# A change to a kernel

A Trainium2 kernel in raw Bass. Each change is traced through the code before it is run; then its result is given, and at the end why.

## The inputs

From the reference program:

~~~python
D_MODEL = 1024
BATCH = 1
SEQ = 512
DEPTH = 2
D_FF = 2816
N_MOD = 9
SSD_INNER = 1024
SSD_HEADDIM = 64
SSD_HEADS = SSD_INNER // SSD_HEADDIM
SSD_GROUPS = 2
SSD_STATE = 128
SSD_CONV = 5
SSD_CHUNK = 128
CONV_CH = SSD_INNER + 2 * SSD_GROUPS * SSD_STATE
MLA_HEADS = 8
QK_NOPE = 128
QK_ROPE = 64
V_DIM = 128
Q_LORA = 512
KV_LORA = 256
ATTN_WIDTH = MLA_HEADS * V_DIM
Q_BLOCK = 128
ROPE_THETA = 10000.0
IN_SPLITS = (SSD_INNER, CONV_CH, 2 * SSD_HEADS, Q_LORA, KV_LORA + QK_ROPE)
IN_COLS = sum(IN_SPLITS)
MIX_WIDTH = SSD_INNER + ATTN_WIDTH
EPS = 1e-6
kernel_name = 'hybrid_ssd_mla_macaron_encoder'
~~~

The reference program's inputs, by name, type and shape:

~~~text
x: float32 [1, 512, 1024]
c: float32 [1, 1024]
positions: int32 [1, 512]
ada_w: float32 [2, 1024, 9216]
ada_b: float32 [2, 9216]
norm_g: float32 [2, 3, 1024]
ffn_w_gate: float32 [2, 2, 1024, 2816]
ffn_w_up: float32 [2, 2, 1024, 2816]
ffn_w_down: float32 [2, 2, 2816, 1024]
w_in: float32 [2, 1024, 3424]
conv_w: float32 [2, 5, 1536]
conv_b: float32 [2, 1536]
dt_bias: float32 [2, 2, 16]
a_log: float32 [2, 2, 16]
d_skip: float32 [2, 16]
ssd_norm_g: float32 [2, 1024]
q_norm_g: float32 [2, 512]
w_q_b: float32 [2, 512, 1536]
kv_norm_g: float32 [2, 256]
w_kv_b: float32 [2, 256, 2048]
attn_norm_g: float32 [2, 1024]
w_out: float32 [2, 2048, 1024]
final_norm_g: float32 [1024]
~~~

## The kernel

This version passes the check below. Parts that the changes do not touch are left out, as marked.

~~~python
from contextlib import ExitStack
import numpy as np
import concourse.bass as bass
from concourse import mybir
F32 = mybir.dt.float32
F32R = mybir.dt.float32r
I32 = mybir.dt.int32
ACT = mybir.ActivationFunctionType
ALU = mybir.AluOpType
AXX = mybir.AxisListType.X
P = 128
DEPTH = 2
SEQ = 512
DM = 1024
DFF = 2816
KC = DM // P
FC = DFF // P
TC = SEQ // P
HEADS = 16
HD = 64
GRP = 2
NST = 128
KSZ = 5
CCH = (DM + 2 * GRP * NST) // P
MH = 8
NOPE, ROPE, VD = 128, 64, 128
QL, KVL = 512, 256
QC, KVC = QL // P, KVL // P
EPS = 1e-6
SOFT = 4 * TC
ATT_SCALE = float(NOPE + ROPE) ** -0.5
THETA = 10000.0
ITEM = 8 * P
UP_ITEMS = 2 * FC
DN_PER = 3
DN_ITEMS = KC * DN_PER
MX_ITEMS = 1 + CCH + 8 + QC + KVC + 1 + KC + 2 * 5 + KC
FF_ITEMS = UP_ITEMS + DN_ITEMS
NI = 2 * FF_ITEMS + MX_ITEMS
assert NI % 2 == 0 and FF_ITEMS % 2 == 0
TR = [0, 1] + list(range(4, CCH))
I_DT, I_CONV, I_Z = 0, 1, 1 + CCH
I_QA = I_Z + 8
I_KV = I_QA + QC
I_KR = I_KV + KVC
I_OS = I_KR + 1
I_MLA = I_OS + KC
I_OA = I_MLA + 10
P_CW = 0
P_CB = P_CW + CCH * KSZ
P_NG = P_CB + CCH
P_SG = P_NG + 3 * KC
P_QG = P_SG + KC
P_KG = P_QG + QC
P_AG = P_KG + KVC
P_AB = P_AG + KC
P_DB = P_AB + 72
P_AL = P_DB + 2 * HEADS
P_DS = P_AL + 2 * HEADS
NPAR = P_DS + HEADS
DVE_STEPS = 179
ADA_Q = 24
PRO_ANGLES = 12
TWO_PI = 2 * np.pi
C1 = 6.28125
C2 = float(np.array([np.array([TWO_PI - C1], np.float32).view(np.int32)[0] & -4096], np.int32).view(np.float32)[0])
C3 = float(TWO_PI - C1 - C2)
ROUND = 1.5 * 2.0 ** 23
PI_IN = 3.1415925
class Signal:
    def __init__(self, sem, per, first=0):
        self.sem, self.per, self.first = sem, per, first
    def at(self, layer, n):
        return layer * self.per + (self.first + n)
class Chain:
    def __init__(self, eng, sig, layer):
        self.eng, self.sig, self.layer, self.n = eng, sig, layer, 0
    def __call__(self, ins):
        ins.then_inc(self.sig.sem, 1)
        self.n += 1
        self.eng.wait_ge(self.sig.sem, self.sig.at(self.layer, self.n))
def build_trunk(nc, xT, cT, pos, invf, consts, params, finalg, w_up, w_dn, w_mx, w_ada, out):
# ... lines 83 to 85 left out
    def at(name, shape, dt, off):
        return nc.alloc_sbuf_tensor_at(name, shape, dt, offset=off)
    def sb(name, shape, dt=F32):
        size = 4
        for d in shape[1:]:
            size *= d
        off = top[0]
        top[0] += -(-size // 32) * 32
        return at(name, shape, dt, off)
    x = sb("x_res", [P, KC, SEQ])
    H0 = top[0]
    hH = sb("h_hi", [P, KC, SEQ], F32R)
    hL = sb("h_lo", [P, KC, SEQ], F32R)
# ... lines 99 to 105 left out
    par = sb("par", [P, NPAR])
# ... lines 107 to 118 left out
    K = 1024
# ... lines 120 to 129 left out
    dec = at("decay", [P, 2, HEADS, P], F32, R0 + 46 * K)
    cbuf = at("conv_acc", [P, 2, SEQ], F32, R0 + 46 * K)
    xs = at("x_feat", [P, 2, SEQ], F32, R0 + 50 * K)
    xdt = at("x_dt", [P, 2, DM], F32, R0 + 62 * K)
    xw = at("x_w", [P, DM], F32, R0 + 70 * K)
    yb = at("y_buf", [P, DM], F32, R0 + 74 * K)
# ... lines 136 to 139 left out
    yt = at("y_feat", [P, 4, P], F32, R0 + 86 * K)
    small = at("ssd_small", [P, 8, P], F32, R0 + 88 * K)
    dtt, adt, sxr, sab, sp1, sp2, uu, sea = (small[:, i, :] for i in range(8))
# ... lines 143 to 146 left out
    cfm = at("c_feat", [P, GRP, SEQ], F32, A0 + 20 * K)
    csT = at("cs_rows", [HEADS, 2, SEQ], F32, R0 + 62 * K)
    dtf = at("dt_feat", [2 * HEADS, SEQ], F32, R0 + 62 * K)
    yt2 = at("y_part", [P, DM], F32, R0 + 94 * K + 512)
# ... lines 151 to 181 left out
    ps = ctx.enter_context(nc.psum_tensor("banks", [P, 8, SEQ], F32))
    cs_dram = nc.dram_tensor("cs_rows_dram", (2, HEADS, SEQ), F32, kind="Internal").ap()
    def sem(name, per=0, first=0):
        return Signal(ctx.enter_context(nc.semaphore(name)), per, first)
    go = sem("go")
    passed = {e: sem(f"passed_{e}") for e in ("gp", "dve", "pe")}
# ... lines 188 to 236 left out
    st_up = sem("state_done", 6)
    cb_mm = sem("cb_mm", 1)
    cb_ok = sem("cb_masked_done", 1)
    r_land = [sem(f"rows_land{d}", 16 * TC) for d in range(2)]
    d_dif = sem("dif_done", 2 * TC)
    d_ex = sem("decay_exp", 2 * TC)
    m_ok = sem("m_done", 2 * TC)
    skip_x = sem("skip_x_done", TC)
    x_dt = sem("x_dt_done", 2 * TC)
    yd_mm = sem("ydiag_mm", TC)
    y_raw = sem("y_gated", TC)
    y_sq = sem("y_sq", 2 * TC)
    y_ms = sem("y_ms", TC)
    y_rs = sem("y_rs", TC)
    y_nm = sem("y_normed", 2 * TC)
    y_tr = sem("y_transposed", 2 * TC)
    y_f = sem("y_feat_done", 2 * TC)
    y_hi = sem("y_hi_done", 2 * TC)
    y_lo = sem("y_lo_done", 2 * TC)
# ... lines 256 to 296 left out
    def rows(ap):
        return ap.rearrange("a p n -> p (a n)")
    def per_head(tile, d, c):
        col = (d * TC + c) * HEADS
        return tile[:, col:col + HEADS].unsqueeze(2).to_broadcast([P, HEADS, HD])
    def heads(t):
        return t.rearrange("p (h n) -> p h n", n=HD)
    @block.sync
    def _(sp):
        sp.dma_start(cin[:, :], cT).then_inc(c_land.sem, 16)
        sp.dma_start(cst[:, :, :], consts).then_inc(pos_land.sem, 16)
        def ada_piece(group, k, m, wait):
            sp.wait_ge(ada_done.sem, wait)
            sp.wait_ge(go.sem, 1)
            src = w_ada[bass.ds(group * ADA_Q + (k * 3 + m), 1), :, :]
            sp.dma_start(ada_in[:, m, :], rows(src)).then_inc(ada_land[m].sem, 16)
        for k in range(KC):
            for m in range(3):
                if k > 1:
                    sp.wait_ge(ada_done.sem, 3 + 3 * (k - 2) + m + 1)
                dst, land = (pro_in, pro_land) if k % 2 else (ada_in, ada_land)
                sp.dma_start(dst[:, m, :], w_ada[k * 3 + m, :, :]).then_inc(land[m].sem, 16)
            if k == 0:
                sp.dma_start(x[:, :, :], xT).then_inc(x_land.sem, 16)
            if k == 1:
                sp.dma_start(posi[:, :], pos.to_broadcast([P, SEQ])).then_inc(pos_land.sem, 16)
                sp.dma_start(invs[:, :], invf).then_inc(pos_land.sem, 16)
                sp.dma_start(fing[:, :], finalg).then_inc(pos_land.sem, 16)
        with sp.Fori(0, DEPTH) as l:
            sp.wait_ge(x_new.sem, x_new.at(l, 0))
            sp.wait_ge(go.sem, 1)
            sp.dma_start(par[:, :], rows(params[bass.ds(l, 1), :, :])).then_inc(par_land.sem, 16)
            def item(n, src):
                sp.wait_ge(w_lo.sem, w_lo.at(l, n - 1))
                sp.wait_ge(go.sem, 1)
                slot = n % 2 if isinstance(n, int) else item.slot
                sp.dma_start(raw[slot][:, :], rows(src)).then_inc(w_land[slot].sem, 16)
            def ffn(j, first):
                up = l * (2 * UP_ITEMS) + j * UP_ITEMS
                dn = l * (2 * DN_ITEMS) + j * DN_ITEMS
                def up_items(i):
                    for q in range(4):
                        item.slot = q % 2
                        item(i * 4 + (first + q), w_up[bass.ds(up + i * 4 + q, 1), :, :])
# ... lines 341 to 367 left out
    def _(gp):
        gp.sem_inc(go.sem, 1)
        gp.sem_inc(w_lo.sem, 2)
        gp.memset(acc[:, :, :], 0.0).then_inc(acc_zero.sem, 1)
        gp.wait_ge(x_land.sem, 16)
        gp.tensor_tensor(sqs[:, :], x[:, 0, :], x[:, 0, :], ALU.mult).then_inc(sq_add.sem, 2)
        for c in range(1, KC):
            gp.wait_ge(sq_add.sem, c + 1)
            gp.tensor_tensor(ms[:, :], x[:, c, :], x[:, c, :], ALU.mult).then_inc(x_sq.sem, 1)
            gp.wait_ge(x_sq.sem, c)
            gp.tensor_tensor(sqs[:, :], sqs[:, :], ms[:, :], ALU.add).then_inc(sq_add.sem, 1)
        with gp.Fori(0, DEPTH) as l:
            def lo(n, slot):
                gp.wait_ge(w_hi.sem, w_hi.at(l, n + 1))
                gp.tensor_tensor(wL[slot][:, :], raw[slot][:, :], wH[slot][:, :],
                                 ALU.subtract).then_inc(w_lo.sem, 1)
            def zero(n_mod, n_x):
                gp.wait_ge(mod_sum.sem, mod_sum.at(l, n_mod))
                if n_x is not None:
                    gp.wait_ge(x_new.sem, x_new.at(l, n_x))
                gp.sem_inc(passed["gp"].sem, 1)
                gp.memset(acc[:, :, :], 0.0).then_inc(acc_zero.sem, 1)
            def ffn(j, first):
                lo(first, 0)
# ... lines 392 to 408 left out
            with gp.Fori(1, (I_QA + 5) // 2) as i:
                for q in range(2):
                    lo(i * 2 + (f + q), q)
            def wait(sig, n):
                gp.wait_ge(sig.sem, sig.at(l, n))
            def skip(c):
                gain = par[:, P_DS:P_DS + HEADS].unsqueeze(2).to_broadcast([P, HEADS, HD])
                gp.tensor_tensor(heads(xw[:, :]), heads(xtok[:, c, :]), gain,
                                 ALU.mult).then_inc(skip_x.sem, 1)
            wait(st_mm, 6)
            skip(0)
            lo(f + I_QA + 5, (I_QA + 5) % 2)
            lo(f + I_QA + 6, (I_QA + 6) % 2)
            for c in range(1, TC):
                wait(yd_mm, c)
                skip(c)
                for d in range(2):
                    gp.tensor_tensor(heads(xdt[:, d, :]), heads(xtok[:, c, :]),
                                     per_head(dtt, d, c), ALU.mult).then_inc(x_dt.sem, 1)
                if c == 1:
                    lo(f + I_OS, I_OS % 2)
                    lo(f + I_OS + 1, (I_OS + 1) % 2)
            with gp.Fori(I_OS // 2 + 1, I_MLA // 2 + 3) as i:
                for q in range(2):
                    lo(i * 2 + (f + q), q)
            def square_heads(hg):
                for h in range(4 * hg, 4 * hg + 4):
                    wait(o_ev, h + 1)
                    first = asum if h == 0 else asq
                    gp.tensor_tensor(first[:, :], ofm[:, h, :], ofm[:, h, :],
                                     ALU.mult).then_inc(a_sq.sem, 1)
                    wait(a_sq, h + 1)
                    if h:
                        gp.tensor_tensor(asum[:, :], asum[:, :], asq[:, :],
                                         ALU.add).then_inc(a_add.sem, 1)
                        wait(a_add, h)
            lo(f + I_MLA + 6, 0)
# ... lines 446 to 449 left out
            gp.sem_inc(passed["gp"].sem, 1)
# ... lines 451 to 455 left out
    def _(act):
# ... lines 457 to 462 left out
        with act.Fori(0, DEPTH) as l:
            def wait(sig, n):
                act.wait_ge(sig.sem, sig.at(l, n))
            def hi(n, slot, nth):
                wait(w_land[slot], nth * 16)
                wait(w_used, n - 1)
                act.activation(wH[slot][:, :], raw[slot][:, :], ACT.Copy).then_inc(w_hi.sem, 1)
            def root(dst, src, inverse, n, done):
                wait(inverse, n)
                act.activation(dst, src, ACT.Sqrt).then_inc(done.sem, 1)
            def norm(n):
                root(rstd[:, :], ms[:, :], ms_done, n + 1, rstd_done)
                for c in range(KC):
                    wait(u_done, n * KC + c + 1)
                    act.activation(hH[:, c, :], sq[:, c, :], ACT.Identity,
                                   bias=mod[:, n, 0, c:c + 1]).then_inc(h_hi.sem, 1)
# ... lines 479 to 498 left out
            def ahead(n):
                while issued[0] <= n:
                    m = FF_ITEMS + issued[0]
                    hi(m, m % 2, m // 2 + 1)
                    issued[0] += 1
            def used(n):
                ahead(n + 1)
                wait(w_used, FF_ITEMS + n + 1)
# ... lines 507 to 510 left out
            for s in range(CCH + 2):
# ... lines 512 to 519 left out
                if s == 3:
                    wait(d_abs, 1)
                    act.activation(sab, sab, ACT.Exp, scale=-1.0).then_inc(d_exp.sem, 1)
                    act.activation(sea[:, 0:2 * HEADS], par[:, P_AL:P_AL + 2 * HEADS],
                                   ACT.Exp).then_inc(d_exp.sem, 1)
                if 1 <= s <= CCH:
                    c = s - 1
                    wait(conv, c + 1)
                    dst = bfm[:, c, :] if c < 2 else cfm[:, c - 2, :] if c < 4 else xs[:, c % 2, :]
                    act.activation(dst, cbuf[:, c % 2, :], ACT.Silu).then_inc(csilu.sem, 1)
                if s - 2 in TR:
                    c = s - 2
                    wait(trx, TR.index(c) + 1)
                    dst = (btok[:, :, c * P:(c + 1) * P] if c < 2
                           else xtok[:, :, (c - 4) * P:(c - 3) * P])
                    act.activation(dst, ps[:, 2 + c % 2, :].rearrange("p (t n) -> p t n", t=TC),
                                   ACT.Copy).then_inc(tev.sem, 1)
            ahead(I_Z + 1)
            wait(cs_cp, 1)
            for d in range(2):
                act.dma_start(cs_dram[d, :, :], csT[:, d, :]).then_inc(cs_out.sem, 16)
            act.activation(cs3[:, :, :], cs3[:, :, :], ACT.Exp).then_inc(cs_exp.sem, 1)
            wait(cs_out, 32)
            def load_rows(c):
                for d in range(2):
                    src = cs_dram[d:d + 1, :, c * P:(c + 1) * P].to_broadcast([P, HEADS, P])
                    act.dma_start(dec[:, d, :, :], src).then_inc(r_land[d].sem, 16)
            def decay_exp(c):
                for d in range(2):
                    wait(d_dif, 2 * c + d + 1)
                    act.activation(dec[:, d, :, :], dec[:, d, :, :], ACT.Exp).then_inc(d_ex.sem, 1)
            load_rows(0)
            for z in range(2):
                used(I_Z + 4 * z + 1)
                used(I_Z + 4 * z + 3)
                for t in range(TC):
                    act.activation(zs[:, t, z * SEQ:(z + 1) * SEQ], ps[:, 4 + t, :],
                                   ACT.Silu).then_inc(z_ev.sem, 1)
            decay_exp(0)
            for q in range(7):
                if q == 5:
                    ahead(I_QA + q + 1)
                    wait(yd_mm, 1)
                    load_rows(1)
                used(I_QA + q)
                act.activation(rawq[:, q, :], ps[:, 2 + q % 2, :], ACT.Copy).then_inc(q_ev.sem, 1)
            ahead(I_OS + 1)
            for c in range(TC):
                if 1 <= c < TC - 1:
                    wait(yd_mm, c + 1)
                    load_rows(c + 1)
                if c == TC - 2:
                    for q in range(6):
                        act.activation(lsq[:, q, :], rawq[:, q, :], ACT.Square
                                       ).then_inc(l_sq.sem, 1)
                wait(y_raw, c + 1)
                for g in range(GRP):
                    act.activation(yt2[:, g * SEQ:(g + 1) * SEQ], yb[:, g * SEQ:(g + 1) * SEQ],
                                   ACT.Square, accum_out=ssq[:, g:g + 1]).then_inc(y_sq.sem, 1)
                if c + 1 < TC:
                    decay_exp(c + 1)
                root(ssq[:, 4:6], ssq[:, 2:4], y_ms, c + 1, y_rs)
                if c == TC - 1:
                    root(rstd[:, :], ms[:, :], l_ms, 1, l_rs)
                    root(rstd2, ms2, l_ms, 2, l_rs)
                for b in range(2):
                    wait(y_f, 2 * c + b + 1)
                    act.activation(hH[:, 4 * b:4 * b + 4, c * P:(c + 1) * P], yt[:, :, :],
                                   ACT.Copy).then_inc(y_hi.sem, 1)
            def rope(r, src, dst, item):
                if r:
                    wait(rp_lo, r)
                act.activation(rt[0][:, :], src, ACT.Copy).then_inc(rp_in.sem, 1)
                ahead(item)
                wait(rp_out, r + 1)
                act.activation(dst, rt[0][:, :], ACT.Copy).then_inc(rp_hi.sem, 1)
            for c in range(6):
                if c % 2 == 0:
                    ahead(I_OS + 2 + c // 2)
                wait(l_u, c + 1)
                dst = qaH[:, c, :] if c < QC else ckH[:, c - QC, :]
                act.activation(dst, rawq[:, c, :], ACT.Copy).then_inc(l_hi.sem, 1)
            ahead(I_OS + 5)
            wait(l_lo, 6)
# ... lines 604 to 642 left out
            for c in range(MH):
                wait(a_u, c + 1)
                act.activation(hH[:, c, :], ofm[:, c, :], ACT.Copy).then_inc(a_hi.sem, 1)
            ahead(MX_ITEMS - 1)
            ffn(1, FF_ITEMS + MX_ITEMS)
# ... lines 648 to 650 left out
    def _(dve):
# ... lines 652 to 654 left out
        steps = [0]
        def pro(ins):
            ins.then_inc(p_step.sem, 1)
            steps[0] += 1
            dve.wait_ge(p_step.sem, steps[0])
        dve.wait_ge(csil_done.sem, 1)
        dve.wait_ge(acc_zero.sem, 1)
        def ada_piece(m, scalar, landed, own, piece=ada_in):
            for sig, n in (landed, own):
                dve.wait_ge(sig.sem, n)
            dve.scalar_tensor_tensor(acc[:, m, :], piece[:, m, :], scalar, acc[:, m, :],
                                     ALU.mult, ALU.add).then_inc(ada_done.sem, 1)
        for k in range(KC):
            for m in range(3):
# ... lines 669 to 688 left out
        with dve.Fori(0, DEPTH) as l:
            do = Chain(dve, v_step, l)
            def wait(sig, n):
                dve.wait_ge(sig.sem, sig.at(l, n))
            def modulation(g):
                wait(mod_sum, g + 1)
                flat = mod[:, g, :, :].rearrange("p a c -> p (a c)")
                do(dve.tensor_tensor(flat, ps[:, 7, 0:ADA_Q],
                                     par[:, P_AB + g * ADA_Q:P_AB + (g + 1) * ADA_Q], ALU.add))
                do(dve.scalar_tensor_tensor(mod[:, g, 1, :], mod[:, g, 1, :], 1.0,
                                            par[:, P_NG + g * KC:P_NG + (g + 1) * KC],
                                            ALU.add, ALU.mult))
                if g != 1:
                    do(dve.tensor_scalar(mod[:, g, 2, :], mod[:, g, 2, :], 0.5, None, ALU.mult))
            def mean(dst, bank, n, done):
                do(dve.tensor_scalar(dst, ps[:, bank, :], 1.0 / n, EPS, ALU.mult, ALU.add))
                dve.reciprocal(dst, dst).then_inc(done.sem, 1)
# ... lines 706 to 709 left out
                def lo(c):
                    wait(h_hi, n * KC + c + 1)
                    dve.scalar_tensor_tensor(hL[:, c, :], sq[:, c, :], mod[:, n, 0, c:c + 1],
                                             hH[:, c, :], ALU.add, ALU.subtract
                                             ).then_inc(h_lo.sem, 1)
# ... lines 715 to 720 left out
            def residual(d, gate, bank):
                dst = x[:, bass.ds(d, 1), :].rearrange("p a n -> p (a n)")
                dve.scalar_tensor_tensor(dst, ps[:, bank, :], gate, dst,
                                         ALU.mult, ALU.add).then_inc(x_new.sem, 1)
            def square(d, n, new):
                src = x[:, bass.ds(d, 1), :].rearrange("p a n -> p (a n)")
                wait(x_new, new)
                wait(sq_add, d + n * KC)
                dve.tensor_tensor(ms[:, :], src, src, ALU.mult).then_inc(sq_mul.sem, 1)
                wait(sq_mul, d + (n * KC + 1))
                dve.tensor_tensor(sqs[:, :], sqs[:, :], ms[:, :], ALU.add).then_inc(sq_add.sem, 1)
# ... lines 732 to 784 left out
            def halves(t):
                return t.rearrange("p (d t h) -> p d t h", d=2, t=TC)
            dtv, adv, xrv = halves(dtt), halves(adt), halves(sxr)
            def softplus_start():
                wait(dt_tr, 1)
                for d in range(2):
                    src = ps[:, 5, 0:P].rearrange("p (t d h) -> p d t h", d=2, t=TC)[:, d, :, :]
                    bias = par[:, P_DB + d * HEADS:P_DB + (d + 1) * HEADS]
                    do(dve.tensor_tensor(xrv[:, d, :, :], src,
                                         bias.unsqueeze(1).to_broadcast([P, TC, HEADS]), ALU.add))
                dve.scalar_tensor_tensor(sab, sxr, -1.0, sxr, ALU.mult, ALU.max).then_inc(d_abs.sem, 1)
            def softplus_end():
                wait(d_exp, 2)
# ... lines 798 to 814 left out
            for s in range(CCH):
                wait(cen, s + 1)
                for k in (0, 1, 3, 4):
# ... lines 818 to 823 left out
                    if k < 4:
                        do(ins)
                ins.then_inc(conv.sem, 1)
                if s == 2:
                    softplus_start()
# ... lines 829 to 836 left out
            for d in range(2):
                for g in range(GRP):
# ... lines 839 to 842 left out
                    if d + g < 2:
                        do(ins)
            ins.then_inc(cb_ok.sem, 1)
            wait(cs_exp, 1)
            to_end, vdec, cdec = (cs3[:, i, :] for i in range(3))
            do(dve.tensor_tensor(uu, dtt, to_end, ALU.mult))
            def weighted(d, c, n):
                if n:
                    wait(st_mm, n)
                dve.tensor_tensor(heads(xw[:, :]), heads(xtok[:, c, :]), per_head(uu, d, c),
                                  ALU.mult).then_inc(u_w.sem, 1)
            def bank2(b):
                return ps[:, b:b + 2, :].rearrange("p b n -> p (b n)")
            def add_state(dst, src, d, c, n):
                wait(st_mm, n + 1)
                if src is None:
                    dve.tensor_copy(dst, bank2(0)).then_inc(st_up.sem, 1)
                    return
                do(dve.tensor_tensor(heads(dst), heads(src), per_head(cdec, d, c), ALU.mult))
                dve.tensor_tensor(dst, dst, bank2(0), ALU.add).then_inc(st_up.sem, 1)
            for n, c in enumerate((3, 2, 1)):
                weighted(1, c, n)
                add_state(sbk[:, c - 1, :], sbk[:, c, :] if n else None, 1, c, n)
            def differences(c):
                for d in range(2):
                    wait(r_land[d], 16 * (c + 1))
                    col = (d * TC + c) * HEADS
                    at_s = sxr[:, col:col + HEADS].unsqueeze(2).to_broadcast([P, HEADS, P])
                    do(dve.tensor_tensor(dec[:, d, :, :], dec[:, d, :, :], at_s, ALU.subtract))
                    dve.tensor_scalar(dec[:, d, :, :], dec[:, d, :, :], 0.0, None,
                                      ALU.min).then_inc(d_dif.sem, 1)
            def masked(c, d):
                wait(d_ex, 2 * c + d + 1)
                view = dec[:, d, :, :].rearrange("p (g h) n -> p g h n", g=GRP)
                cb = cbm[:, d, c, :, :].unsqueeze(2).to_broadcast([P, GRP, HEADS // GRP, P])
                dve.tensor_tensor(view, view, cb, ALU.mult).then_inc(m_ok.sem, 1)
            differences(0)
            for d in range(2):
                dve.tensor_tensor(heads(xdt[:, d, :]), heads(xtok[:, 0, :]), per_head(dtt, d, 0),
                                  ALU.mult).then_inc(x_dt.sem, 1)
            weighted(0, 0, 3)
            for d in range(2):
                masked(0, d)
            for c in range(TC - 1):
                if c:
                    weighted(0, c, 3 + c)
                add_state(sf[c][:, :], sf[c - 1][:, :] if c else None, 0, c, 3 + c)
            for c in range(TC):
                wait(yd_mm, c + 1)
                part = bank2(0)
                for d in range(2):
                    if c == (TC - 1 if d else 0):
                        continue
                    do(dve.tensor_tensor(heads(yt2[:, :]), heads(bank2(2 + 2 * d)),
                                         per_head(vdec, d, c), ALU.mult))
                    do(dve.tensor_tensor(yb[:, :], yt2[:, :], part, ALU.add))
                    part = yb[:, :]
                dve.tensor_tensor(yb[:, :], yb[:, :], zs[:, c, :], ALU.mult).then_inc(y_raw.sem, 1)
                if c + 1 < TC:
                    differences(c + 1)
                wait(y_sq, 2 * c + 2)
                do(dve.tensor_scalar(ssq[:, 2:4], ssq[:, 0:2], 1.0 / SEQ, EPS, ALU.mult, ALU.add))
                dve.reciprocal(ssq[:, 2:4], ssq[:, 2:4]).then_inc(y_ms.sem, 1)
                if c + 1 < TC:
                    masked(c + 1, 0)
                else:
                    wait(l_sum, 1)
                    mean(ms[:, :], 4, QL, l_ms)
                    wait(l_sum, 2)
                    mean(ms2, 5, KVL, l_ms)
                wait(y_rs, c + 1)
                for g in range(GRP):
                    half = yb[:, g * SEQ:(g + 1) * SEQ]
                    dve.tensor_scalar(half, half, ssq[:, 4 + g:5 + g], None,
                                      ALU.mult).then_inc(y_nm.sem, 1)
                if c + 1 < TC:
                    masked(c + 1, 1)
                for b in range(2):
                    wait(y_tr, 2 * c + b + 1)
                    if 2 * c + b:
                        wait(y_lo, 2 * c + b)
                    gain = par[:, P_SG + 4 * b:P_SG + 4 * b + 4].unsqueeze(2).to_broadcast([P, 4, P])
                    dve.tensor_tensor(yt[:, :, :],
                                      ps[:, 6 + b, :].rearrange("p (k n) -> p k n", k=4), gain,
                                      ALU.mult).then_inc(y_f.sem, 1)
                    wait(y_hi, 2 * c + b + 1)
                    put = (slice(None), slice(4 * b, 4 * b + 4), slice(c * P, (c + 1) * P))
                    dve.tensor_tensor(hL[put], yt[:, :, :], hH[put],
                                      ALU.subtract).then_inc(y_lo.sem, 1)
            def mix_residual(first, d, bank):
                wait(w_used, f + first + d + 1)
                dve.scalar_tensor_tensor(x[:, d, :], ps[:, bank + d % 2, :], mod[:, 1, 2, d:d + 1],
                                         x[:, d, :], ALU.mult, ALU.add).then_inc(x_new.sem, 1)
            def scaled(src, gain, row, n, sig_u, sig_hi, sig_lo, dsts, count):
                def lo(c):
                    wait(sig_hi, c + 1)
                    h, lo_ = dsts(c)
                    dve.tensor_tensor(lo_, src[:, c, :], h, ALU.subtract).then_inc(sig_lo.sem, 1)
                for c in range(n, n + count):
                    dve.scalar_tensor_tensor(src[:, c, :], src[:, c, :], gain(c), row,
                                             ALU.mult, ALU.mult).then_inc(sig_u.sem, 1)
                    if c > n:
                        lo(c - 1)
                lo(n + count - 1)
            def rope(r, dstH, dstL):
                wait(rp_mm, r + 1)
                if r:
                    wait(rp_lo, r)
                do(dve.tensor_tensor(rt[1][:, :], ps[:, 2, :], sinT[:, :], ALU.mult))
                do(dve.tensor_tensor(rt[0][:, :], rt[0][:, :], cosT[:, :], ALU.mult))
                dve.tensor_tensor(rt[0][:, :], rt[0][:, :], rt[1][:, :],
                                  ALU.add).then_inc(rp_out.sem, 1)
                wait(rp_hi, r + 1)
                dve.tensor_tensor(dstL, rt[0][:, :], dstH, ALU.subtract).then_inc(rp_lo.sem, 1)
            for d in range(KC):
                mix_residual(I_OS, d, 6)
# ... lines 959 to 968 left out
            for hg in range(2):
                for h in range(4):
                    wait(k_hi, 4 * hg + h + 1)
                    dve.tensor_tensor(kL[:, h, :], ps[:, h, :], kH[:, h, :],
                                      ALU.subtract).then_inc(k_lo.sem, 1)
                for t in range(TC):
                    wait(v_hi, 4 * hg + t + 1)
                    dve.tensor_tensor(vL[:, t, :], ps[:, 4 + t, :], vH[:, t, :],
                                      ALU.subtract).then_inc(v_lo.sem, 1)
                for p in range(2):
                    rope(1 + 2 * hg + p, qrH[:, p, :], qrL[:, p, :])
                for h in range(4):
                    wait(qn_hi, 4 * hg + h + 1)
                    dve.tensor_tensor(qnL[:, h, :], ps[:, 3 + h, :], qnH[:, h, :],
                                      ALU.subtract).then_inc(qn_lo.sem, 1)
                for s in range(SOFT + 2):
                    n = SOFT * hg + s
# ... lines 986 to 1000 left out
                    if s >= 2:
# ... lines 1002 to 1005 left out
                        dve.tensor_tensor(ptL[put],
                                          ps[:, 6 + m % 2, :].rearrange("p (k n) -> p k n", k=TC),
                                          ptH[put], ALU.subtract).then_inc(p_lo.sem, 1)
            wait(a_sum, 1)
            mean(ms[:, :], 6, DM, a_ms)
# ... lines 1011 to 1020 left out
        dve.tensor_scalar(ms[:, :], ps[:, 6, :], 1.0 / DM, EPS,
                          ALU.mult, ALU.add).then_inc(p_step.sem, 1)
        dve.wait_ge(p_step.sem, PRO_ANGLES + 1)
        dve.reciprocal(ms[:, :], ms[:, :]).then_inc(f_ms.sem, 1)
# ... lines 1025 to 1029 left out
    def _(pe):
        pe.sem_inc(w_used.sem, 2)
        pe.wait_ge(pos_land.sem, 64)
        def three(dst, aH, aL, bH, bL, first, last):
            pe.matmul(dst, aH, bH, start=first, stop=False)
            pe.matmul(dst, aH, bL, start=False, stop=False)
            return pe.matmul(dst, aL, bH, start=False, stop=last)
        with pe.Fori(0, DEPTH) as l:
            def wait(sig, n):
                pe.wait_ge(sig.sem, sig.at(l, n))
            def mod_vectors(g):
                wait(ada_done, ADA_Q * g)
                for q in range(3 * KC):
                    m, c = divmod(q, KC)
                    last = pe.matmul(ps[:, 7, q:q + 1], acc[:, m, c * P:(c + 1) * P],
                                     ones[:, 0:1], start=True, stop=True)
                last.then_inc(mod_sum.sem, 1)
            def sum_squares(n):
                wait(sq_add, n * KC)
                pe.matmul(ps[:, 6, :], ones, sqs[:, :], start=True, stop=True
                          ).then_inc(n_sum.sem, 1)
            def blocks(dst, slot, n, rhsH, rhsL, k0=0, last=KC, width=P, off=0,
                       arrive=None):
                for b in range(n):
                    if arrive is not None:
                        wait(arrive[0], arrive[1] + b + 1)
                    w = slice(b * width + off, b * width + off + P)
                    k = k0 + b
                    end = three(dst, wH[slot][:, w], wL[slot][:, w], rhsH[:, k, :], rhsL[:, k, :],
                                k == 0, k == last - 1)
                return end
            def ffn(j, first):
# ... lines 1062 to 1065 left out
                with pe.Fori(0, FC // 2) as i:
                    for s in range(2):
                        for q in range(2):
# ... lines 1069 to 1071 left out
                            blocks(ps[:, 2 * q + s, :], q, KC, hH, hL,
                                   arrive=None if s or q else (h_lo, 2 * j * KC)).then_inc(w_used.sem, 1)
                if j == 0:
                    mod_vectors(1)
                pe.sem_inc(passed["pe"].sem, 1)
                with pe.Fori(0, KC // 2) as i:
                    for q in range(6):
# ... lines 1079 to 1082 left out
                        n = min(8, FC - 8 * part)
                        wait(ff_lo, FC * j + 8 * part + n)
                        blocks(ps[:, 4 + s, :], q % 2, n, ffH, ffL, 8 * part,
                               FC).then_inc(w_used.sem, 1)
            ffn(0, 0)
            f = FF_ITEMS
            def ready(n):
                wait(w_lo, f + n + 1)
                return n % 2
# ... lines 1092 to 1100 left out
            for s in range(CCH + 2):
                if s < CCH:
                    if s >= 2:
                        wait(conv, s - 1)
                    slot = ready(I_CONV + s)
                    blocks(ps[:, s % 2, :], slot, KC, hH, hL).then_inc(w_used.sem, 1)
                if s == 0:
                    wait(dt_cp, 1)
# ... lines 1109 to 1137 left out
            last.then_inc(cs_mm.sem, 1)
            wait(tev, len(TR))
            for g in range(GRP):
                for t in range(TC):
# ... lines 1142 to 1145 left out
            def state(c, n):
                wait(u_w, n + 1)
                for g in range(GRP):
                    last = pe.matmul(ps[:, g, :], btok[:, c, g * NST:(g + 1) * NST],
                                     xw[:, g * SEQ:(g + 1) * SEQ], start=True, stop=True)
                last.then_inc(st_mm.sem, 1)
# ... lines 1152 to 1164 left out
                    last.then_inc(w_used.sem, 1)
                    n = 4 * z + q - 2
                    if n in (0, 2, 4):
                        if n:
                            wait(st_up, n // 2)
                        state(3 - n // 2, n // 2)
            def off_diagonal(c):
                tok = slice(c * P, (c + 1) * P)
                if c:
                    wait(y_raw, c)
                for d in range(2):
                    if c == (TC - 1 if d else 0):
                        continue
                    src = sbk[:, c, :] if d else sf[c - 1][:, :]
                    for g in range(GRP):
                        pe.matmul(ps[:, 2 + 2 * d + g, :], cfm[:, g, tok],
                                  src[:, g * SEQ:(g + 1) * SEQ], start=True, stop=True)
                wait(skip_x, c + 1)
                for g in range(GRP):
                    pe.matmul(ps[:, g, :], ident, xw[:, g * SEQ:(g + 1) * SEQ],
                              start=True, stop=False)
            def diagonal(c):
                wait(x_dt, 2 * c + 2)
                wait(m_ok, 2 * c + 2)
                for h in range(HEADS):
                    g, col = divmod(h * HD, SEQ)
                    for d in range(2):
                        last = pe.matmul(ps[:, g, col:col + HD], dec[:, d, h, :],
                                         xdt[:, d, h * HD:(h + 1) * HD],
                                         start=False, stop=(h % 8 == 7 and d == 1))
                last.then_inc(yd_mm.sem, 1)
            def transposed(c):
                wait(y_nm, 2 * c + 2)
                if c:
                    wait(y_lo, 2 * c)
                for b in range(2):
                    for k in range(4):
                        col = (4 * b + k) * P
                        last = pe.transpose(ps[:, 6 + b, k * P:(k + 1) * P], yb[:, col:col + P],
                                            ident)
                    last.then_inc(y_tr.sem, 1)
            wait(cb_ok, 1)
            for q in range(7):
                if q >= 2:
                    wait(q_ev, q - 1)
                slot = ready(I_QA + q)
                blocks(ps[:, 2 + q % 2, :], slot, KC, hH, hL).then_inc(w_used.sem, 1)
                if q < 3:
                    wait(st_up, 3 + q)
                    state(q, 3 + q)
                if q == 4:
                    wait(st_up, 6)
                    wait(z_ev, 2 * TC)
                    off_diagonal(0)
                    diagonal(0)
            wait(q_ev, 7)
            for c in range(TC):
                if c + 1 < TC:
                    off_diagonal(c + 1)
                    transposed(c)
                    diagonal(c + 1)
                else:
                    for q in range(6):
                        wait(l_sq, q + 1)
                        bank, k, n = (4, q, QC) if q < QC else (5, q - QC, KVC)
                        last = pe.matmul(ps[:, bank, :], ones, lsq[:, q, :],
                                         start=(k == 0), stop=(k == n - 1))
                        if k == n - 1:
                            last.then_inc(l_sum.sem, 1)
                    transposed(c)
            def rotate(r):
                wait(rp_in, r + 1)
                pe.matmul(ps[:, 2, :], perm, rt[0][:, :], start=True, stop=True
                          ).then_inc(rp_mm.sem, 1)
            def out_half(first, new, bank, arrive=None):
                for d in range(KC):
                    wait(x_new, new + d - 1)
                    slot = ready(first + d)
                    blocks(ps[:, bank + d % 2, :], slot, KC, hH, hL,
                           arrive=None if d else arrive).then_inc(w_used.sem, 1)
                    if first == I_OS and d == 4:
                        rotate(0)
            wait(y_lo, 2 * TC)
            out_half(I_OS, KC, 6)
            wait(l_lo, 6)
            wait(rp_lo, 1)
            for hg in range(2):
# ... lines 1252 to 1289 left out
                for s in range(SOFT + 3):
                    n = SOFT * hg + s
                    if s < SOFT:
# ... lines 1293 to 1300 left out
                        three(bank, qrH[r, h // 2, tok], qrL[r, h // 2, tok], krH[r, :],
                              krL[r, :], False, True).then_inc(s_mm.sem, 1)
                    if s >= 3 and (s - 3) % TC == TC - 1:
                        h = (n - 3) // TC
# ... lines 1305 to 1321 left out
            wait(a_add, MH - 1)
            pe.matmul(ps[:, 6, :], ones, asum[:, :], start=True, stop=True).then_inc(a_sum.sem, 1)
            out_half(I_OA, 2 * KC, 4, (a_lo, 0))
            ffn(1, FF_ITEMS + MX_ITEMS)
        pe.wait_ge(sq_add.sem, sq_add.at(DEPTH, 0))
        pe.matmul(ps[:, 6, :], ones, sqs[:, :], start=True, stop=True).then_inc(f_sum.sem, 1)
def chunks(v, n):
    return np.swapaxes(v.reshape(v.shape[:-1] + (n, P)), -1, -2)
def blocks_of(w, cols):
    w = w[:, cols]
    return np.transpose(w.reshape(-1, P, w.shape[1]), (1, 0, 2)).reshape(P, -1)
def padded(a):
    out = np.zeros((P, ITEM), a.dtype)
    out[:, :a.shape[1]] = a
    return out
def up_items(g, u):
    out = []
    for f in range(FC):
        for w in (g, u):
            out.append(blocks_of(w, slice(f * P, (f + 1) * P)))
    return out
def down_items(w):
    out = []
    for d in range(KC):
        b = blocks_of(w, slice(d * P, (d + 1) * P))
        out += [padded(b[:, q * ITEM:(q + 1) * ITEM]) for q in range(DN_PER)]
    return out
# ... lines 1349 to 1380 left out
def kernel(**inputs):
# ... lines 1382 to 1394 left out
    def wide(v):
        return np.broadcast_to(v.reshape(1, -1), (P, v.size))
# ... lines 1397 to 1425 left out
    args = [nc.dram_tensor(n, v.shape, mybir.dt.from_np(v.dtype), kind="ExternalInput").ap()
            for n, v in arrays.items()]
    out = nc.dram_tensor("out", (P, KC, SEQ), F32, kind="ExternalOutput").ap()
# ... lines 1429 to 1433 left out
~~~

## The check

Each version is built for the chip and then run in the instruction-level simulator with its race detector on. The run must end, and the outputs must be finite and agree with the reference within bounds. A version can fail by a data race, a semaphore race, a deadlock, NaN or inf, wrong values, a read of memory that it has not written, or a refusal by the build. The simulator fills memory that was never written with NaN and refuses most reads of bytes that still belong to an earlier tile. The race detector takes semaphore waits and drains, with what follows from them, as order. Queue order serves between TensorE's matmuls and transposes, except in the row-tile case below; on another engine it does not order a compute instruction's write after an earlier compute instruction's read, whatever the distance. It also counts as data races, when nothing orders them, two engines on one PSUM bank and 32-partition quadrant, reads included; two matmuls from different row tiles of one tiling mode into one bank and quadrant; and two Pool instructions in which different Q7 cores both read or both write the same 16 partitions, the cores being counted from each operand's start partition. A wait on an engine's compute instruction covers its earlier compute instructions. Most reads of SBUF or PSUM bytes last written under another tensor's name are refused, padding included.

## Change 1, to the kernel above

~~~diff
--- before.py
+++ after.py
@@ -58,7 +58,7 @@
 P_AL = P_DB + 2 * HEADS
 P_DS = P_AL + 2 * HEADS
 NPAR = P_DS + HEADS
-DVE_STEPS = 179
+DVE_STEPS = 171
 ADA_Q = 24
 PRO_ANGLES = 12
 TWO_PI = 2 * np.pi
@@ -243,7 +243,10 @@
     m_ok = sem("m_done", 2 * TC)
     skip_x = sem("skip_x_done", TC)
     x_dt = sem("x_dt_done", 2 * TC)
-    yd_mm = sem("ydiag_mm", TC)
+    off_mm = sem("y_off_mm", TC)
+    off_rd = sem("y_off_read", TC)
+    yd_mm = sem("ydiag_mm", 2 * TC)
+    part_rd = sem("ydiag_read", TC)
     y_raw = sem("y_gated", TC)
     y_sq = sem("y_sq", 2 * TC)
     y_ms = sem("y_ms", TC)
@@ -415,12 +418,18 @@
                 gain = par[:, P_DS:P_DS + HEADS].unsqueeze(2).to_broadcast([P, HEADS, HD])
                 gp.tensor_tensor(heads(xw[:, :]), heads(xtok[:, c, :]), gain,
                                  ALU.mult).then_inc(skip_x.sem, 1)
+            def y_lo_part(c):
+                for b in range(2):
+                    wait(y_hi, 2 * c + b + 1)
+                    put = (slice(None), slice(4 * b, 4 * b + 4), slice(c * P, (c + 1) * P))
+                    gp.tensor_tensor(hL[put], yt[:, :, :], hH[put],
+                                     ALU.subtract).then_inc(y_lo.sem, 1)
             wait(st_mm, 6)
             skip(0)
             lo(f + I_QA + 5, (I_QA + 5) % 2)
             lo(f + I_QA + 6, (I_QA + 6) % 2)
             for c in range(1, TC):
-                wait(yd_mm, c)
+                wait(yd_mm, 2 * c)
                 skip(c)
                 for d in range(2):
                     gp.tensor_tensor(heads(xdt[:, d, :]), heads(xtok[:, c, :]),
@@ -428,6 +437,9 @@
                 if c == 1:
                     lo(f + I_OS, I_OS % 2)
                     lo(f + I_OS + 1, (I_OS + 1) % 2)
+                y_lo_part(c - 1)
+            y_lo_part(TC - 1)
+            gp.sem_inc(passed["gp"].sem, 1)
             with gp.Fori(I_OS // 2 + 1, I_MLA // 2 + 3) as i:
                 for q in range(2):
                     lo(i * 2 + (f + q), q)
@@ -540,34 +552,35 @@
                 act.dma_start(cs_dram[d, :, :], csT[:, d, :]).then_inc(cs_out.sem, 16)
             act.activation(cs3[:, :, :], cs3[:, :, :], ACT.Exp).then_inc(cs_exp.sem, 1)
             wait(cs_out, 32)
-            def load_rows(c):
-                for d in range(2):
-                    src = cs_dram[d:d + 1, :, c * P:(c + 1) * P].to_broadcast([P, HEADS, P])
-                    act.dma_start(dec[:, d, :, :], src).then_inc(r_land[d].sem, 16)
-            def decay_exp(c):
-                for d in range(2):
-                    wait(d_dif, 2 * c + d + 1)
-                    act.activation(dec[:, d, :, :], dec[:, d, :, :], ACT.Exp).then_inc(d_ex.sem, 1)
-            load_rows(0)
+            def load_rows(c, d):
+                if c:
+                    wait(yd_mm, 2 * c - 1 + d)
+                src = cs_dram[d:d + 1, :, c * P:(c + 1) * P].to_broadcast([P, HEADS, P])
+                act.dma_start(dec[:, d, :, :], src).then_inc(r_land[d].sem, 16)
+            def decay_exp(c, d):
+                wait(d_dif, 2 * c + d + 1)
+                act.activation(dec[:, d, :, :], dec[:, d, :, :], ACT.Exp).then_inc(d_ex.sem, 1)
+            for d in range(2):
+                load_rows(0, d)
             for z in range(2):
                 used(I_Z + 4 * z + 1)
                 used(I_Z + 4 * z + 3)
                 for t in range(TC):
                     act.activation(zs[:, t, z * SEQ:(z + 1) * SEQ], ps[:, 4 + t, :],
                                    ACT.Silu).then_inc(z_ev.sem, 1)
-            decay_exp(0)
+            for d in range(2):
+                decay_exp(0, d)
             for q in range(7):
                 if q == 5:
                     ahead(I_QA + q + 1)
-                    wait(yd_mm, 1)
-                    load_rows(1)
+                    load_rows(1, 0)
                 used(I_QA + q)
                 act.activation(rawq[:, q, :], ps[:, 2 + q % 2, :], ACT.Copy).then_inc(q_ev.sem, 1)
             ahead(I_OS + 1)
             for c in range(TC):
-                if 1 <= c < TC - 1:
-                    wait(yd_mm, c + 1)
-                    load_rows(c + 1)
+                if c + 1 < TC:
+                    decay_exp(c + 1, 0)
+                    load_rows(c + 1, 1)
                 if c == TC - 2:
                     for q in range(6):
                         act.activation(lsq[:, q, :], rawq[:, q, :], ACT.Square
@@ -577,8 +590,10 @@
                     act.activation(yt2[:, g * SEQ:(g + 1) * SEQ], yb[:, g * SEQ:(g + 1) * SEQ],
                                    ACT.Square, accum_out=ssq[:, g:g + 1]).then_inc(y_sq.sem, 1)
                 if c + 1 < TC:
-                    decay_exp(c + 1)
+                    decay_exp(c + 1, 1)
                 root(ssq[:, 4:6], ssq[:, 2:4], y_ms, c + 1, y_rs)
+                if c + 2 < TC:
+                    load_rows(c + 2, 0)
                 if c == TC - 1:
                     root(rstd[:, :], ms[:, :], l_ms, 1, l_rs)
                     root(rstd2, ms2, l_ms, 2, l_rs)
@@ -863,20 +878,20 @@
             for n, c in enumerate((3, 2, 1)):
                 weighted(1, c, n)
                 add_state(sbk[:, c - 1, :], sbk[:, c, :] if n else None, 1, c, n)
-            def differences(c):
-                for d in range(2):
-                    wait(r_land[d], 16 * (c + 1))
-                    col = (d * TC + c) * HEADS
-                    at_s = sxr[:, col:col + HEADS].unsqueeze(2).to_broadcast([P, HEADS, P])
-                    do(dve.tensor_tensor(dec[:, d, :, :], dec[:, d, :, :], at_s, ALU.subtract))
-                    dve.tensor_scalar(dec[:, d, :, :], dec[:, d, :, :], 0.0, None,
-                                      ALU.min).then_inc(d_dif.sem, 1)
+            def differences(c, d):
+                wait(r_land[d], 16 * (c + 1))
+                col = (d * TC + c) * HEADS
+                at_s = sxr[:, col:col + HEADS].unsqueeze(2).to_broadcast([P, HEADS, P])
+                do(dve.tensor_tensor(dec[:, d, :, :], dec[:, d, :, :], at_s, ALU.subtract))
+                dve.tensor_scalar(dec[:, d, :, :], dec[:, d, :, :], 0.0, None,
+                                  ALU.min).then_inc(d_dif.sem, 1)
             def masked(c, d):
                 wait(d_ex, 2 * c + d + 1)
                 view = dec[:, d, :, :].rearrange("p (g h) n -> p g h n", g=GRP)
                 cb = cbm[:, d, c, :, :].unsqueeze(2).to_broadcast([P, GRP, HEADS // GRP, P])
                 dve.tensor_tensor(view, view, cb, ALU.mult).then_inc(m_ok.sem, 1)
-            differences(0)
+            for d in range(2):
+                differences(0, d)
             for d in range(2):
                 dve.tensor_tensor(heads(xdt[:, d, :]), heads(xtok[:, 0, :]), per_head(dtt, d, 0),
                                   ALU.mult).then_inc(x_dt.sem, 1)
@@ -887,25 +902,41 @@
                 if c:
                     weighted(0, c, 3 + c)
                 add_state(sf[c][:, :], sf[c - 1][:, :] if c else None, 0, c, 3 + c)
+            def off_parts(c):
+                wait(off_mm, c + 1)
+                if c:
+                    wait(y_tr, 2 * c)
+                dirs = [d for d in range(2) if c != (TC - 1 if d else 0)]
+                for d, dst in zip(dirs, (yt2, yb)):
+                    ins = dve.tensor_tensor(heads(dst[:, :]), heads(bank2(2 + 2 * d)),
+                                            per_head(vdec, d, c), ALU.mult)
+                    if len(dirs) == 2:
+                        do(ins)
+                if len(dirs) == 2:
+                    ins = dve.tensor_tensor(yt2[:, :], yt2[:, :], yb[:, :], ALU.add)
+                ins.then_inc(off_rd.sem, 1)
+                wait(off_rd, c + 1)
+            def y_features(c, b):
+                wait(y_tr, 2 * c + b + 1)
+                if 2 * c + b:
+                    wait(y_lo, 2 * c + b)
+                gain = par[:, P_SG + 4 * b:P_SG + 4 * b + 4].unsqueeze(2).to_broadcast([P, 4, P])
+                dve.tensor_tensor(yt[:, :, :], ps[:, 6 + b, :].rearrange("p (k n) -> p k n", k=4),
+                                  gain, ALU.mult).then_inc(y_f.sem, 1)
+            differences(1, 0)
             for c in range(TC):
-                wait(yd_mm, c + 1)
-                part = bank2(0)
-                for d in range(2):
-                    if c == (TC - 1 if d else 0):
-                        continue
-                    do(dve.tensor_tensor(heads(yt2[:, :]), heads(bank2(2 + 2 * d)),
-                                         per_head(vdec, d, c), ALU.mult))
-                    do(dve.tensor_tensor(yb[:, :], yt2[:, :], part, ALU.add))
-                    part = yb[:, :]
+                off_parts(c)
+                wait(yd_mm, 2 * c + 2)
+                dve.tensor_tensor(yb[:, :], bank2(0), yt2[:, :], ALU.add).then_inc(part_rd.sem, 1)
+                wait(part_rd, c + 1)
                 dve.tensor_tensor(yb[:, :], yb[:, :], zs[:, c, :], ALU.mult).then_inc(y_raw.sem, 1)
                 if c + 1 < TC:
-                    differences(c + 1)
+                    masked(c + 1, 0)
+                    differences(c + 1, 1)
                 wait(y_sq, 2 * c + 2)
                 do(dve.tensor_scalar(ssq[:, 2:4], ssq[:, 0:2], 1.0 / SEQ, EPS, ALU.mult, ALU.add))
                 dve.reciprocal(ssq[:, 2:4], ssq[:, 2:4]).then_inc(y_ms.sem, 1)
-                if c + 1 < TC:
-                    masked(c + 1, 0)
-                else:
+                if c + 1 == TC:
                     wait(l_sum, 1)
                     mean(ms[:, :], 4, QL, l_ms)
                     wait(l_sum, 2)
@@ -917,18 +948,10 @@
                                       ALU.mult).then_inc(y_nm.sem, 1)
                 if c + 1 < TC:
                     masked(c + 1, 1)
-                for b in range(2):
-                    wait(y_tr, 2 * c + b + 1)
-                    if 2 * c + b:
-                        wait(y_lo, 2 * c + b)
-                    gain = par[:, P_SG + 4 * b:P_SG + 4 * b + 4].unsqueeze(2).to_broadcast([P, 4, P])
-                    dve.tensor_tensor(yt[:, :, :],
-                                      ps[:, 6 + b, :].rearrange("p (k n) -> p k n", k=4), gain,
-                                      ALU.mult).then_inc(y_f.sem, 1)
-                    wait(y_hi, 2 * c + b + 1)
-                    put = (slice(None), slice(4 * b, 4 * b + 4), slice(c * P, (c + 1) * P))
-                    dve.tensor_tensor(hL[put], yt[:, :, :], hH[put],
-                                      ALU.subtract).then_inc(y_lo.sem, 1)
+                y_features(c, 0)
+                if c + 2 < TC:
+                    differences(c + 2, 0)
+                y_features(c, 1)
             def mix_residual(first, d, bank):
                 wait(w_used, f + first + d + 1)
                 dve.scalar_tensor_tensor(x[:, d, :], ps[:, bank + d % 2, :], mod[:, 1, 2, d:d + 1],
@@ -1171,32 +1194,34 @@
             def off_diagonal(c):
                 tok = slice(c * P, (c + 1) * P)
                 if c:
-                    wait(y_raw, c)
+                    wait(off_rd, c)
                 for d in range(2):
                     if c == (TC - 1 if d else 0):
                         continue
                     src = sbk[:, c, :] if d else sf[c - 1][:, :]
                     for g in range(GRP):
-                        pe.matmul(ps[:, 2 + 2 * d + g, :], cfm[:, g, tok],
-                                  src[:, g * SEQ:(g + 1) * SEQ], start=True, stop=True)
+                        last = pe.matmul(ps[:, 2 + 2 * d + g, :], cfm[:, g, tok],
+                                         src[:, g * SEQ:(g + 1) * SEQ], start=True, stop=True)
+                last.then_inc(off_mm.sem, 1)
+                if c:
+                    wait(part_rd, c)
                 wait(skip_x, c + 1)
                 for g in range(GRP):
                     pe.matmul(ps[:, g, :], ident, xw[:, g * SEQ:(g + 1) * SEQ],
                               start=True, stop=False)
-            def diagonal(c):
-                wait(x_dt, 2 * c + 2)
-                wait(m_ok, 2 * c + 2)
+            def diagonal(c, d):
+                wait(x_dt, 2 * c + d + 1)
+                wait(m_ok, 2 * c + d + 1)
                 for h in range(HEADS):
                     g, col = divmod(h * HD, SEQ)
-                    for d in range(2):
-                        last = pe.matmul(ps[:, g, col:col + HD], dec[:, d, h, :],
-                                         xdt[:, d, h * HD:(h + 1) * HD],
-                                         start=False, stop=(h % 8 == 7 and d == 1))
+                    last = pe.matmul(ps[:, g, col:col + HD], dec[:, d, h, :],
+                                     xdt[:, d, h * HD:(h + 1) * HD],
+                                     start=False, stop=(h % 8 == 7 and d == 1))
                 last.then_inc(yd_mm.sem, 1)
             def transposed(c):
                 wait(y_nm, 2 * c + 2)
                 if c:
-                    wait(y_lo, 2 * c)
+                    wait(y_f, 2 * c)
                 for b in range(2):
                     for k in range(4):
                         col = (4 * b + k) * P
@@ -1216,13 +1241,15 @@
                     wait(st_up, 6)
                     wait(z_ev, 2 * TC)
                     off_diagonal(0)
-                    diagonal(0)
+                    diagonal(0, 0)
+                    diagonal(0, 1)
             wait(q_ev, 7)
             for c in range(TC):
                 if c + 1 < TC:
                     off_diagonal(c + 1)
+                    diagonal(c + 1, 0)
                     transposed(c)
-                    diagonal(c + 1)
+                    diagonal(c + 1, 1)
                 else:
                     for q in range(6):
                         wait(l_sq, q + 1)
~~~

### Trace

1. Hunks in order.
 - `DVE_STEPS` 179 to 171: period of the DVE chain semaphore.
 - New `off_mm`, `off_rd`, `part_rd` (TC each); `yd_mm` period 2*TC.
 - Pool: new `y_lo_part` reads yt and hH, writes hL, increments `y_lo`; `skip(c)` waits `yd_mm` 2c; one more `passed["gp"]` increment.
 - Act: `load_rows` and `decay_exp` split per direction and moved; buffer dec.
 - DVE: `differences` split and hoisted; `off_parts` reads banks 2-5 into yt2/yb; banks 0-1 are read separately; `y_features` loses the hL write and the `y_hi` wait.
 - PE: `off_diagonal` waits `off_rd`, `part_rd`; `diagonal` split per d; `transposed` waits `y_f`, not `y_lo`; diagonal(c+1,0) goes ahead of transposed(c).

2. Chain count. The old loop made two `do` calls per direction. Directions for c=0..3 are 1,2,2,1, so 12. The new `off_parts` calls `do` only when `len(dirs) == 2`: c=1 and c=2, two each, 4. `differences` still makes 8 in all, and the `ssq` step is unchanged. 179-12+4=171, so layer 1 starts at the right value.

3. Counts of the new signals per layer. `off_mm`: one per `off_diagonal`, 4. `off_rd`: one per `off_parts`, 4. `part_rd`: 4. `yd_mm`: two per chunk, 8. `y_lo`: two per `y_lo_part`, called for 0..3, 8. All match their periods. `y_lo` now comes from Pool only. `x_dt` has DVE for values 1-2 and Pool from 3 on; Pool's first increment follows `wait(yd_mm, 2)`, and diagonal(0,1) had waited `x_dt` 2, so the two sources are ordered.

4. Order of `d_dif`. DVE issues (0,0),(0,1), then (1,0) before the loop; trip 0 issues (1,1) and (2,0); trip 1 (2,1),(3,0); trip 2 (3,1). That is 2c+d+1 throughout. Act exps run (0,0),(0,1), then (c+1,0),(c+1,1) per trip. `masked` follows the same sequence, so m_ok 2c+d+1 names the right half.

5. Does the hoisted `differences(1, 0)` hang DVE? It needs r_land[0]=32, from Act's `load_rows(1, 0)` at q==5, which waits `yd_mm` 1. PE reaches diagonal(0,0) at q==4 on st_up 6, z_ev 8, skip_x 1, x_dt 1 and m_ok 1; the DVE parts are all issued before the hoist, and Pool's skip(0) needs only st_mm 6. PE's q=4 block needs q_ev 3, which Act gives at q=2. No cycle.

6. First trip of the loop. Act: exp(1,0) has d_dif 3; load_rows(1,1) waits yd_mm 2, present after diagonal(0,1). DVE: off_parts(0) on off_mm 1, then yd_mm 2, part_rd 1, y_raw 1, masked(1,0) on d_ex 3, differences(1,1) on the second load, then y_sq 2. Act squares before exp(1,1), which waits d_dif 4, already issued by DVE ahead of its y_sq wait. Act's root, then `load_rows(2, 0)` waits yd_mm 3. PE gives that after off_rd 1, part_rd 1, skip_x 2, x_dt 3, m_ok 3. Pool supplies skip and x_dt at c=1 ahead of its `lo` and `y_lo_part(0)`. So Act moves on to y_f 1, which follows y_nm 2, transposed(0) and y_tr 1. DVE's differences(2,0) needs r_land[0]=48, a load issued before Act's y_f wait. y_features(0,1) needs y_lo 1 from Pool, which needs y_hi 1 and, before it, `lo(f + I_OS, ...)`; Act's `ahead(I_OS + 1)` comes before its loop. The ring opens.

7. Middle and last trips. c=1: off_diagonal(2) waits off_rd 2, part_rd 2, skip_x 3; Pool reaches skip(2) after yd_mm 4 and y_lo 2, both produced by then. Act's load_rows(3,0) waits yd_mm 5, diagonal(2,0), needing m_ok 5 from masked(2,0) issued straight after y_raw 2. c=2: load_rows(3,1) waits yd_mm 6; transposed(1) ahead of it needs y_nm 4 and y_f 2. The lsq squares follow that wait, as they formerly followed the end of chunk 2's diagonal. c=3: DVE waits l_sum; PE computes it before transposed(3), from l_sq issued at Act's c=2. Pool finishes y_lo 8, then enters its loop; PE's `wait(y_lo, 2 * TC)` is met. Act's next `ahead(I_OS + 2)` lies after its own y_hi 8, so Pool's later `lo` of that item blocks nothing earlier.

8. PSUM. Banks 2-5 are rewritten by off_diagonal(c) after off_rd c, whose increment follows both reads (each waited through `do`, or the sole instruction). Banks 0-1 are reopened after `part_rd` c. The l_sum matmuls use banks 4,5, last read in off_parts(2), and off_diagonal(3) waited off_rd 3. During PE's q=5,6 into banks 3 and 2, read by Act, DVE touches 4,5 then 0,1: disjoint. Banks 6,7: `wait(y_f, 2 * c)` covers both DVE reads, and nothing else reads them here, so dropping `y_lo` loses nothing. Accumulation: the ident matmul with start=True clears banks 0-1 only; the transposes that fall between the two diagonal halves lie in 6-7.

9. dec reuse. load_rows(c,d) waits yd_mm 2c-1+d. For (1,0) that is 1, diagonal(0,0); for (2,1) it is 4, diagonal(1,1). That half is PE's last reader, and earlier DVE and Act accesses precede it through m_ok and d_ex. The other half's bytes are not written by that DMA. Each `r_land[d]` has one load in flight, since the next load follows consumption of the previous one.

10. yt2 and yb on DVE. For c≥1, off_parts writes yt2 after y_sq (Act's write) and part_rd (DVE's read), and yb after y_tr 2c, both transposes. Within it, yt2, yb and the in-place add are separated by `do` waits; yb is rewritten after `wait(off_rd, c + 1)`, which closes the write after the add's read. The banks 0-1 add has one PSUM input. The gate multiply follows part_rd. Could the first yt2 write now come too early for an alias formerly covered by yd_mm 1? The r_land[0]=32 wait before the loop hangs on a DMA that Act issued after yd_mm 1, now diagonal(0,0), so the order behind that half is kept; diagonal(0,1) reads only dec and xdt, which do not share yt2's bytes. Act's yt2 write follows y_raw.

11. yt, hH, hL. yt is rewritten on y_lo 2c+b; Pool's subtraction waits y_hi, so that covers both readers. Across layers the y_lo 8 wait on PE, then `w_used` on DVE, orders the rest. The Pool write to hL follows y_hi, y_f, y_tr, hence PE's last block at q=6 that read hL; PE rereads after y_lo 8. All Pool operands start at partition 0 in SBUF, so each core keeps its own partitions: the Trainium skill gives core k partitions 16k to 16k+15 and no PSUM access, and none is asked for. The views are [128,4,128] on all three, in the F32/F32R mix of Pool's `lo`.

12. xw and xdt on Pool: skip(c) and x_dt wait `yd_mm` 2c, after both halves of chunk c-1 and the ident matmul. Pool's extra `passed["gp"]` increment has no printed waiter; lines near its declaration are left out, but its period is 0 and printed uses only increment.

13. Weighing. No count, order or bank was found open. The riskiest new access is Pool writing hL from yt while DVE reuses yt; `wait(y_lo, 2 * c + b)` in `y_features` and `wait(y_hi, 2 * c + b + 1)` close it. The tightest wait ring, Act's load_rows(2,0) ahead of y_f, opens because diagonal(1,0) needs nothing from y_hi. Remaining doubt lies in unseen lines. The forecast is a pass.

Verdict before the run: it passes the check (chance of passing: 89 in 100).

### Result

The version passed the check.

## Why change 1 passed

A near version deadlocked:

~~~text
DeadlockException: Deadlock detected!
simulate(): machine quiescent with 24 timeline(s) still parked — deadlock:
  Core 0: ACT waits for DVE, DVE waits for ACT.
  The program has branches, so an instruction said to be still to come may never run.
  Core 0: ACT is stuck at I-1879 (Activation, kernel.py:601): y_feat_done (Sem178) is 1 and must be >= 2. DVE I-3617 (TensorTensor, kernel.py:923) adds 1 on each pass of its loop, and DVE is stuck in that loop at I-3621; 7 more instructions would add to it.
  Core 0: DVE is stuck at I-3621 (TensorTensor, kernel.py:884): rows_land0 (Sem161) is 32 and must be >= 48. ACT I-1728 (DMACopy, kernel.py:560) adds 16 on each 
~~~

From that version to this one:

~~~diff
--- before.py
+++ after.py
@@ -553,14 +553,14 @@
             act.activation(cs3[:, :, :], cs3[:, :, :], ACT.Exp).then_inc(cs_exp.sem, 1)
             wait(cs_out, 32)
-            def load_rows(c):
-                for d in range(2):
-                    if c:
-                        wait(yd_mm, 2 * c - 1 + d)
-                    src = cs_dram[d:d + 1, :, c * P:(c + 1) * P].to_broadcast([P, HEADS, P])
-                    act.dma_start(dec[:, d, :, :], src).then_inc(r_land[d].sem, 16)
+            def load_rows(c, d):
+                if c:
+                    wait(yd_mm, 2 * c - 1 + d)
+                src = cs_dram[d:d + 1, :, c * P:(c + 1) * P].to_broadcast([P, HEADS, P])
+                act.dma_start(dec[:, d, :, :], src).then_inc(r_land[d].sem, 16)
             def decay_exp(c, d):
                 wait(d_dif, 2 * c + d + 1)
                 act.activation(dec[:, d, :, :], dec[:, d, :, :], ACT.Exp).then_inc(d_ex.sem, 1)
-            load_rows(0)
+            for d in range(2):
+                load_rows(0, d)
             for z in range(2):
                 used(I_Z + 4 * z + 1)
@@ -574,5 +574,5 @@
                 if q == 5:
                     ahead(I_QA + q + 1)
-                    load_rows(1)
+                    load_rows(1, 0)
                 used(I_QA + q)
                 act.activation(rawq[:, q, :], ps[:, 2 + q % 2, :], ACT.Copy).then_inc(q_ev.sem, 1)
@@ -580,7 +580,6 @@
             for c in range(TC):
                 if c + 1 < TC:
-                    if c:
-                        load_rows(c + 1)
                     decay_exp(c + 1, 0)
+                    load_rows(c + 1, 1)
                 if c == TC - 2:
                     for q in range(6):
@@ -594,4 +593,6 @@
                     decay_exp(c + 1, 1)
                 root(ssq[:, 4:6], ssq[:, 2:4], y_ms, c + 1, y_rs)
+                if c + 2 < TC:
+                    load_rows(c + 2, 0)
                 if c == TC - 1:
                     root(rstd[:, :], ms[:, :], l_ms, 1, l_rs)
~~~

The easiest break is in trip 0. DVE runs `differences(c + 2, 0)` between its two `y_features` calls, so it needs `rows_land0` at 16*(2+1) = 48 before it can raise `y_feat_done` to 2. Act must therefore issue that load before it waits for 2. The line that keeps this right is `load_rows(c + 2, 0)`, placed after `root(ssq[:, 4:6], ...)` and ahead of the `wait(y_f, 2 * c + b + 1)` loop. Its own wait is `yd_mm` 3, which comes from `diagonal(1, 0)`. PE issues that before `transposed(0)`, and it needs `m_ok` 3, `x_dt` 3, `skip_x` 2, `off_rd` 1 and `part_rd` 1. None of these depends on `y_hi`.

The near version loaded both halves by `load_rows(c + 1)` at the top of trip c for c ≥ 1, so rows for chunk 2 came only in trip 1, after Act's `y_f` waits of trip 0. The message shows that ring: Act I-1879 has `y_feat_done` 1 and needs 2, while DVE I-3621 has `rows_land0` 32 and needs 48.

The rule comes from the code and the message: each engine runs its stream in order, so an increment written behind a blocked wait never arrives.

On a chip. No chip run of this version is shown, and a pass in the simulator leaves that open.

The trace in hindsight. The forecast was right. Step 6 decided it: "a load issued before Act's y_f wait" is the exact line order whose absence deadlocked the near version. Recounted: 179-12+4 = 171; `yd_mm` targets 3, 4, 5 and 6 for the loads (2,0), (2,1), (3,0) and (3,1); `rows_land0` 48 for chunk 2. Step 13 names the Pool write to hL as the riskiest access and the load ring as the tightest wait ring; the ring is where the near version failed. Step 12 rests partly on left-out lines for `passed["gp"]`, and step 11 on unseen code; the pass settles these for the simulator and checker only.

To carry over. When work is hoisted between two steps that another engine consumes, check that the engine issuing its load does so before its own wait for the second step, and that the load's wait needs nothing behind that step.
